# A change to a kernel

A Trainium2 kernel in raw Bass. Each change is traced through the code before it is run; then its result is given, and at the end why.

## The inputs

From the reference program:

~~~python
D_MODEL = 1024
BATCH = 1
SEQ = 512
DEPTH = 2
DEC_BATCH = 8
DEC_SEQ = 16
PAST_LEN = 512
CHUNK = 64
QBLOCK = 128
N_A = DEPTH // 2
N_B = DEPTH - N_A
H_A = 4
DK_A = D_MODEL // 2 // H_A
DV_A = D_MODEL // H_A
KD_A = H_A * DK_A
VD_A = H_A * DV_A
GATE_RANK = 16
GATE_TAU = 16.0
IN_A = 2 * KD_A + 2 * VD_A + GATE_RANK
H_B = 8
NOPE = 128
ROPE = 64
V_B = D_MODEL // H_B
VD_B = H_B * V_B
Q_LORA = 384
KV_LORA = 256
IN_B = Q_LORA + VD_B
ROPE_BASE = 10000.0
EPS = 1e-6
kernel_name = "yoco_gla_mla_streaming_step"
_drawn_inputs = setup_inputs
def setup_inputs(seed: int = 0) -> dict:
    key = jax.random.key(seed)
    ks = jax.random.split(key, 24)
    f32 = jnp.float32
    def w(k, shape, fan_in):
        return jax.random.normal(k, shape, f32) * (fan_in ** -0.5)
    def g(k, shape):
        return 1.0 + 0.05 * jax.random.normal(k, shape, f32)
    return {
        "x_prompt": jax.random.normal(ks[0], (BATCH, SEQ, D_MODEL), f32),
        "x_sample": jax.random.normal(ks[1], (DEC_BATCH, DEC_SEQ, D_MODEL), f32),
        "state_gla": jax.random.normal(ks[2], (N_A, DEC_BATCH, H_A, DK_A, DV_A), f32),
        "cache_ckv": jax.random.normal(ks[3], (DEC_BATCH, PAST_LEN, KV_LORA), f32),
        "cache_krope": jax.random.normal(ks[4], (DEC_BATCH, PAST_LEN, ROPE), f32),
        "a_norm_pre": g(ks[5], (N_A, D_MODEL)),
        "a_w_in": w(ks[6], (N_A, D_MODEL, IN_A), D_MODEL),
        "a_w_gate2": w(ks[7], (N_A, GATE_RANK, KD_A), GATE_RANK),
        "a_b_gate": 0.1 * jax.random.normal(ks[8], (N_A, KD_A), f32),
        "a_head_norm": g(ks[9], (N_A, VD_A)),
        "a_w_out": w(ks[10], (N_A, VD_A, D_MODEL), VD_A),
        "a_norm_post": g(ks[11], (N_A, D_MODEL)),
        "kv_norm": g(ks[12], (D_MODEL,)),
        "kv_w_down": w(ks[13], (D_MODEL, KV_LORA + ROPE), D_MODEL),
        "kv_latent_norm": g(ks[14], (KV_LORA,)),
        "kv_w_uk": w(ks[15], (KV_LORA, H_B * NOPE), KV_LORA),
        "kv_w_uv": w(ks[16], (KV_LORA, VD_B), KV_LORA),
        "b_norm_pre": g(ks[17], (N_B, D_MODEL)),
        "b_w_in": w(ks[18], (N_B, D_MODEL, IN_B), D_MODEL),
        "b_q_norm": g(ks[19], (N_B, Q_LORA)),
        "b_w_uq": w(ks[20], (N_B, Q_LORA, H_B * (NOPE + ROPE)), Q_LORA),
        "b_w_out": w(ks[21], (N_B, VD_B, D_MODEL), VD_B),
        "b_norm_post": g(ks[22], (N_B, D_MODEL)),
    }
def setup_inputs(seed=0):
    import zlib
    import numpy as np
    out = dict(_drawn_inputs(seed))
    spreads = {}
    factors = {}
    for name, (base, spread) in spreads.items():
        noise = np.random.default_rng([zlib.crc32(name.encode()), seed]).standard_normal(out[name].shape)
        drawn = base * np.exp(spread * noise) if base else spread * noise
        out[name] = __import__('jax').numpy.asarray(drawn.astype(out[name].dtype))
    for name, factor in factors.items():
        out[name] = (out[name] * factor).astype(out[name].dtype)
    return out
~~~

## The kernel

This version passes the check below. Parts that the changes do not touch are left out, as marked.

~~~python
import concourse.bass as bass
from concourse import mybir
from contextlib import ExitStack
P = 128
D = 1024
KD = D // P
SEQ = 512
SB, SL = 8, 16
PAST = 512
NP = SEQ // P
NT = NP + 1
TOK = NT * P
HALF = TOK // 2
HA, DK, DV = 4, 128, 256
RANK = 16
HB, NOPE, ROPE, VB = 8, 128, 64, 128
RH = ROPE // 2
QL, KL = 384, 256
KQ, KC = QL // P, KL // P
EPS = 1e-6
NEG = -float(2 ** 120)
SCALE = (NOPE + ROPE) ** -0.5
PIECE = 1024
NSTAGE = 3
NBANK = 4
def columns(sizes):
    out, at = {}, 0
    for name, n in sizes:
        out[name] = (at, at + n)
        at += n
    return out, at
CONST, NCONST = columns((("ident", P), ("mask_p", P), ("mask_s", P), ("member", SB), ("cos", NT * RH), ("sin", NT * RH)))
CONST_R, NCONST_R = columns((("cum_p", P + 2), ("cum_s", P + 2), ("early", P), ("late", P), ("ones", P), ("others", 2 * P)))
def slabs():
    def halves(w, base, gain):
        return [[(w, k, k + 4, base, 256, gain)] for k in (0, 4)]
    def nope(h):
        return ("b_w_uq", 0, KQ, h * (NOPE + ROPE), NOPE, "b_q_norm"), ("kv_w_uk", 0, KC, h * NOPE, NOPE, None)
    out = {"glr": [[("a_w_in", 0, KD, 2 * HA * DK + 2 * HA * DV, RANK, "a_norm_pre")]]}
    for h in range(HA):
        qk = [[("a_w_in", 0, KD, h * DK, DK, "a_norm_pre")], [("a_w_in", 0, KD, (HA + h) * DK, DK, "a_norm_pre")]]
        v, g = (halves("a_w_in", base + h * DV, "a_norm_pre") for base in (2 * HA * DK, 2 * HA * DK + HA * DV))
        for name, x in ((("v", h), v), (("qk", h), qk), (("g", h), g)) if h == 0 else ((("qk", h), qk), (("v", h), v), (("g", h), g)):
            out[name] = x
    for s in range(4):
        out["wo", "A", s] = halves("a_w_out", s * 256, "a_head_norm")
    out["kvc"] = halves("kv_w_down", 0, "kv_norm")
    out["kvr"] = [[("kv_w_down", 0, KD, KL, ROPE, "kv_norm")]]
    out["ql0"] = halves("b_w_in", 0, "b_norm_pre")
    out["ql1"] = [[("b_w_in", 0, KD, 256, 128, "b_norm_pre")]]
    gb = {("gb", s): halves("b_w_in", QL + s * 256, "b_norm_pre") for s in range(4)}
    uqr = [[("uq_rope", 0, KQ, h * ROPE, 4 * ROPE, "b_q_norm")] for h in (0, 4)]
    pre = {("pre", p): [list(nope(2 * p + i)) for i in range(2)] for p in range(HB // 2)}
    for name in (("gb", 3), ("gb", 2), "uqr", ("pre", 0), ("gb", 1), ("pre", 1), ("gb", 0), ("pre", 2), ("pre", 3)):
        out[name] = uqr if name == "uqr" else gb.get(name) or pre[name]
    for h in range(HB):
        out["hd", h] = [[*nope(h), ("kv_w_uv", h % 2, h % 2 + 1, (h // 2) * 2 * VB, 2 * VB, None)]]
    out["uv"] = [[("kv_w_uv", k, k + 1, 0, HB * VB, None)] for k in range(KC)]
    for s in range(4):
        out["wo", "B", s] = halves("b_w_out", s * 256, None)
    return out
SLABS = slabs()
SLAB_NO = {name: n for n, name in enumerate(SLABS)}
PIECES = [(name, j) for name, pieces in SLABS.items() for j in range(len(pieces))]
PIECE_NO = {p: n for n, p in enumerate(PIECES)}
SLAB_NAMES = list(SLABS)
def stage_counts():
    count, out = [0] * NSTAGE, []
    for n, (name, j) in enumerate(PIECES):
        for w, k0, k1, *_ in SLABS[name][j]:
            count[n % NSTAGE] += 16 * (k1 - k0 if w == "uq_rope" else 1)
        out.append(count[n % NSTAGE])
    return out
STAGE_COUNT = stage_counts()
def steps():
    out = []
    def load(name):
        out.extend(("piece", name, j) for j in range(len(SLABS[name])))
# ... lines 79 to 94 left out
        last = h + 1 == HA
# ... lines 96 to 118 left out
def project_out(out, load, ph):
# ... lines 120 to 124 left out
    for t in range(NT + 2):
# ... lines 126 to 129 left out
        if ph == "A" and 0 <= t - 1 < NT:
            out += [("rx", t - 1)]
        if t < NT:
            out += [("r", ph, t), ("keep", t) if ph == "A" else ("oy", t)]
        if ph == "A" and t == NT - 1:
            load("kvc")
            load("kvr")
def latent_layer(out, load):
    out += [("lc",), ("lcs",)]
    load("ql0")
    out += [("lr",)]
    load("ql1")
    out += [("cn",), ("och",), ("qa",), ("qas",)]
    load(("gb", 3))
    out += [("qb",), ("qs",)]
    load(("gb", 2))
    out += [("gb", 3, 0), ("cT", 0), ("cT", 1), ("gb", 3, 1), ("cT", 2), ("cT", 3), ("cT", 4)]
    load("uqr")
    out += [("gb", 2, 0)] + [("qT", t) for t in range(NT)] + [("gb", 2, 1)]
    load(("pre", 0))
    out += [("qr", 0), ("qr", 1), ("qrT", 0), ("qr", 2), ("qrT", 1), ("qr", 3), ("qrT", 2), ("qr", 4)]
    load(("gb", 1))
    out += [("qns", 0), ("wt", 0), ("qrT", 3)]
    load(("pre", 1))
    out += [("gb", 1, 0), ("qrT", 4), ("qabs", 0), ("gb", 1, 1)]
    load(("gb", 0))
    out += [("qns", 1), ("wt", 1)]
    load(("pre", 2))
    out += [("gb", 0, 0), ("qabs", 1), ("gb", 0, 1)]
    load(("pre", 3))
    out += [("qns", 2), ("wt", 2)]
    load(("hd", 0))
    out += [("ldc", 0), ("ldc", 1), ("qabs", 2), ("qns", 3), ("wt", 3)]
    load(("hd", 1))
    out += [("ct", 0), ("cr", 0), ("qn", 0), ("kh", 0), ("vh", 0), ("qabs", 3)]
    for h in range(HB):
        more = h + 1 < HB
        out += [("S", h, 0), ("S", h, 1), ("ss", h), ("cs", h), ("N", h, 0), ("N", h, 1)]
        if h:
            out += [("cx", h - 1)]
        if more:
            out += [("qn", h + 1)]
        out += [("T", h, 0), ("T", h, 1), ("st", h)]
        if more:
            out += [("kh", h + 1)]
            load(("hd", h + 2) if h + 2 < HB else "uv")
        out += [("sv", h)] if not more else []
        out += [("O", h), ("Oh", h)]
        if more:
            out += [("ct", h + 1), ("cr", h + 1)]
            if h + 2 < HB:
                out += [("ldc", h + 2)]
            if h % 2:
                out += [("vh", h // 2 + 1)]
            out += [("sv", h)]
    out += [("cx", SB - 1), ("ldk",)]
    load(("wo", "B", 0))
    out += [("so",), ("soh",)]
    load(("wo", "B", 1))
PARTS = {
    "const": ("act",), "piece": ("sp", "pool", "act", "dve"), "lds": ("sp",), "sts": ("sp",), "stp": ("sp",), "ldr": ("sp",),
    "och": ("sp",), "ldc": ("sp",), "oy": ("sp",), "keep": ("sp",), "ldk": ("sp",), "yt": ("pe", "act"), "qns": ("pe", "act", "dve"), "xn": ("act", "pool", "dve"), "xT": ("pe", "act", "dve"), "glr": ("pe", "act"),
    "z": ("pe", "dve", "act"), "ln": ("act",), "lg": ("dve",), "c": ("pe", "act"), "e": ("act",),
    "q": ("pe", "dve", "act"), "k": ("pe", "dve", "act"), "qlo": ("dve",), "klo": ("dve",),
    "v": ("pe", "act", "dve"), "vs": ("pe", "act", "dve"), "kT": ("pe", "act", "dve"), "sc": ("pe", "dve", "act"),
    "sclo": ("dve",), "gt": ("pe", "act", "dve"), "gts": ("pe", "act", "dve"), "U": ("pe", "dve", "act"),
    "Slo": ("dve",), "os": ("pe", "act", "pool", "dve"), "o": ("pe", "act", "pool", "dve"), "Us": ("pe", "dve"),
    "oT": ("pe", "act", "dve"), "y": ("pe", "act", "dve"), "ys": ("pe", "act", "dve"), "r": ("pool", "dve", "act"),
    "rx": ("pool", "dve"), "lc": ("pe", "act", "pool", "dve"), "lcs": ("pe", "act", "pool", "dve"), "lr": ("pe", "dve"),
    "cn": ("act", "dve"), "cT": ("pe", "act", "dve"), "qa": ("pe", "act", "dve"), "qas": ("pe", "act", "dve"),
    "qb": ("pe", "act", "dve"), "qs": ("pool", "dve"), "gb": ("pe", "act", "dve"),
    "qT": ("pe", "act", "dve"), "qr": ("pe", "dve"), "qrT": ("pe", "act", "dve"), "qn": ("pe", "act", "dve"),
    "wt": ("pe", "act"), "N": ("dve",), "Oh": ("act", "dve"), "cx": ("pe", "act", "dve"), "soh": ("act", "dve"), "kh": ("pe", "act", "dve"), "vh": ("pe", "act", "dve"), "qabs": ("pe", "act", "dve"),
    "S": ("pe", "dve", "act"), "T": ("pe", "act", "dve"), "O": ("pe", "dve"), "ct": ("pe", "act", "dve"),
    "cr": ("pe", "act", "dve"), "ss": ("pe", "dve", "act"), "cs": ("pool",),
    "st": ("pe", "act", "dve"), "sv": ("pe", "dve"), "so": ("pe", "dve"),
}
def parts(step):
    if step[0] == "piece" and not any(w[5] for w in SLABS[step[1]][step[2]]):
        return ("sp", "act", "dve")
    return PARTS[step[0]]
LAST_READER = {k: [e for e in p if e in ("act", "dve")][-1] for k, p in PARTS.items() if "pe" in p}
LAST_READER.update({k: "dve" for k in ("q", "k", "sc", "U")})
LAST_READER["S"] = LAST_READER["ss"] = LAST_READER["z"] = "act"
STEPS = steps()
assert len(set(STEPS)) == len(STEPS)
def count_parts():
    at = {e: {} for e in ("pe", "act", "dve", "pool")}
    for s in STEPS:
        for e in at.keys() & set(parts(s)):
            at[e][s] = len(at[e]) + 1
    return at
AT = count_parts()
def read_out(step):
    return ("dve", "r", *step[1:]) if step[0] == "yt" else (LAST_READER[step[0]], *step)
BANKED = [s for s in STEPS if "pe" in PARTS[s[0]]]
BANK_NO = {s: n for n, s in enumerate(BANKED)}
USERS = {"glr": ("glr",), "kvc": ("lcs",), "kvr": ("lr",), "ql0": ("qas",), "ql1": ("qb",), "uqr": ("qr", NT - 1), "uv": ("so",)}
for _h in range(HA):
    USERS["qk", _h], USERS["v", _h], USERS["g", _h] = ("k", _h), ("vs", _h), ("gts", _h)
for _ph in "AB":
    for _s in range(4):
        USERS["wo", _ph, _s] = ("ys", _ph, _s) if _s < 2 else ("yt", _ph, NT - 1)
for _s in range(4):
    USERS["gb", _s], USERS["pre", _s] = ("gb", _s, 1), ("wt", _s)
for _h in range(HB):
    USERS["hd", _h] = ("kh", _h) if _h % 2 else ("vh", _h // 2)
STAT = {}
# ... lines 238 to 242 left out
NSTAT = max(b for _, b in STAT.values())
UNITS = ((3, 0), (2, 1))
KEY_UNITS = ((0, 3), (1, 2))
def program(nc, dram, outs):
    fp32, fp32r = mybir.dt.float32, mybir.dt.float32r
    ALU, ACT, AX = mybir.AluOpType, mybir.ActivationFunctionType, mybir.AxisListType
    MUL, ADD, SUB = ALU.mult, ALU.add, ALU.subtract
    (y_prompt, y_sample, st_prompt, st_sample, ckv_prompt, krope_prompt, ckv_sample, krope_sample) = outs
    kept = nc.dram_tensor("kept_rows", (P, NT, D), fp32, kind="Internal").ap()
    w_dram = {n: dram[n].rearrange("(k p) n -> p k n", p=P) for n in
              ("kv_w_down", "kv_w_uk", "kv_w_uv")}
    for n in ("a_w_in", "a_w_out", "b_w_in", "b_w_uq", "b_w_out"):
        w_dram[n] = dram[n][0].rearrange("(k p) n -> p k n", p=P)
    uq_rope = w_dram["b_w_uq"].rearrange("p k (h n) -> p k h n", n=NOPE + ROPE)
    ctx = ExitStack()
    with ctx:
        def sem(name):
            return ctx.enter_context(nc.semaphore(name))
        place = [-(-nc.sbuf_base // 64) * 64]
        def sb(name, shape, dt=fp32):
            size = 4
            for n in shape[1:]:
                size *= n
            at = place[0]
            place[0] += -(-size // 32) * 32
            assert place[0] <= nc.sbuf_usable_end, (name, place[0])
            return nc.alloc_sbuf_tensor_at(name, shape, dt, offset=at)
        def pair(name, shape):
            return sb(name + "_hi", shape, fp32r), sb(name + "_lo", shape, fp32r)
        def raw(ap):
            return ap.bitcast(fp32)
        def over(ap, n):
            return ap.unsqueeze(2).to_broadcast([ap.shape[0], ap.shape[1], n])
        def times(ap, n):
            return ap.unsqueeze(1).to_broadcast([ap.shape[0], n, ap.shape[1]])
        stage = [sb(f"stage{i}", [P, PIECE]) for i in range(NSTAGE)]
        slab_at = [place[0] + 8 * PIECE * i for i in range(4)]
# ... lines 280 to 282 left out
        gain = {n: sb("gain_" + n, [P, k]) for n, k in
                (("a_norm_pre", KD), ("a_head_norm", KD), ("kv_norm", KD), ("b_norm_pre", KD), ("b_q_norm", KQ))}
# ... lines 285 to 289 left out
        junk = sb("junk", [P, D])
# ... lines 291 to 295 left out
        hat = pair("hat", [P, KD, TOK])
# ... lines 297 to 316 left out
        place[0] = z_at
# ... lines 318 to 320 left out
        place[0] = phase_at
# ... lines 322 to 332 left out
        krn = sb("krn", [P, NT, ROPE])
        thb = sb("thb", [P, 2 * TOK])
# ... lines 335 to 337 left out
        qln = flat_rows[:, 0:NT * QL].rearrange("p (t n) -> p t n", n=QL)
        gateT = flat_rows.rearrange("p (h n) -> p h n", n=TOK)
        place[0] = rows_at
        oT_lo = sb("oT_lo", [P, HB, TOK], fp32r)
        place[0] = qlT_at
        y_rows = sb("y_rows", [P, NT, D])
        place[0] = qS_at
# ... lines 345 to 347 left out
        place[0] = qS_s_at
        oS_s = sb("oS_s", [P, HB, P], fp32r)
        place[0] = temp_at
        qrn, rtmp = sb("qrn", [P, HB * ROPE]), sb("rtmp", [P, HB * ROPE])
        place[0] = temp_at
        pT = [pair(f"pT{i}", [P, TOK]) for i in range(2)]
        prob = [sb(f"prob{i}", [P, NT, P]) for i in range(2)]
        place[0] = hat_at
# ... lines 356 to 358 left out
        cn = pair("cn", [P, PAST // P, KL])
# ... lines 360 to 362 left out
        sprob = sb("sprob", [P, NT, P])
        ctxn = sb("ctxn", [P, KL])
        assert place[0] <= phase_at
        place[0] = hat_at
        xB = sb("xB", [P, NT, D])
        place[0] = slab_at[2] + 4 * PIECE
        vN_hi = sb("vN_hi", [P, NP, 2 * VB], fp32r)
        place[0] = slab_at[3] + 4 * PIECE
        vN_lo = sb("vN_lo", [P, NP, 2 * VB], fp32r)
        vN = (vN_hi, vN_lo)
        craw = []
        for i in range(2):
            place[0] = slab_at[i] + 4 * PIECE
            craw.append(sb(f"craw{i}", [P, PAST // P, KL]))
        place[0] = gate_at
        kraw = [sb(f"kraw{i}", [P, PAST // P, ROPE]) for i in range(2)]
        pb = [ctx.enter_context(nc.psum_tensor(f"bank{i}", [P, 2, 512], fp32)) for i in range(NBANK)]
        flat = [b[:, :, :].rearrange("p a n -> p (a n)") for b in pb]
        def cst(name, p=P):
            a, b = CONST[name]
            return const[0:p, a:b]
        def cst_r(name, p=P):
            a, b = CONST_R[name]
            return const_r[0:p, a:b]
        ident = cst("ident")
        def rotary_to(t, p):
            return qS[p, :, t * P:(t + 1) * P] if t < NP else qS_s[p, :, :, :].rearrange("p b h n -> p h b n")
        def rotary_from(row, t):
            v = row[0:ROPE, :].rearrange("p (h n) -> p h n", n=P)
            return v if t < NP else v.rearrange("p h (b n) -> p h b n", n=SL)
        def by_stream(x, h):
            return x.rearrange("p k b (h n) -> p k b h n", n=SL)[:, :, :, h, :]
        def S1(name, src=None, t=None):
            a, b = STAT[name]
            src = stat if src is None else src
            return src[:, a:b] if t is None else src[:, a + t:a + t + 1]
# ... lines 399 to 401 left out
        stage_in = [sem(f"stage{i}_in") for i in range(NSTAGE)]
# ... lines 403 to 406 left out
        def after(eng, who, *step):
            eng.wait_ge(done[who], AT[who][step])
        def before_bank(eng, step):
            n = BANK_NO[step]
            if n >= NBANK:
                after(eng, *read_out(BANKED[n - NBANK]))
            return pb[n % NBANK], flat[n % NBANK]
        def banks(step):
            n = BANK_NO[step] % NBANK
            return pb[n], flat[n]
        def weights(name):
            return slab[SLAB_NO[name] % 2]
        def used(name, j):
            return sum((w[2] - w[1]) * w[4] for w in SLABS[name][j])
        block = ctx.enter_context(nc.Block())
        @block.sync
        def _(sp):
            def load_piece(name, j):
                n = PIECE_NO[name, j]
                if n >= NSTAGE:
                    after(sp, "dve", "piece", *PIECES[n - NSTAGE])
                at = 0
                for w, k0, k1, c0, nc_, _g in SLABS[name][j]:
                    size = (k1 - k0) * nc_
                    if w == "uq_rope":
                        h0 = c0 // ROPE
                        for k in range(k0, k1):
                            sp.dma_start(stage[n % NSTAGE][:, at + k * nc_:at + (k + 1) * nc_].rearrange("p (h n) -> p h n", n=ROPE),
                                         uq_rope[:, k, h0:h0 + 4, NOPE:NOPE + ROPE]).then_inc(stage_in[n % NSTAGE], 16)
                    else:
                        sp.dma_start(stage[n % NSTAGE][:, at:at + size].rearrange("p (k n) -> p k n", n=nc_),
                                     w_dram[w][:, k0:k1, c0:c0 + nc_]).then_inc(stage_in[n % NSTAGE], 16)
                    at += size
            def load_x(t):
                sp.dma_start(rows[:, t, :], dram["x_prompt"][0, t * P:(t + 1) * P, :] if t < NP
                             else dram["x_sample"].rearrange("b l d -> (b l) d")).then_inc(x_in[t], 16)
# ... lines 443 to 445 left out
            sp.dma_start(const_raw[:, :], dram["const_r"]).then_inc(consts_in, 16)
            for n, g in gain.items():
                sp.dma_start(g[:, :], dram[n]).then_inc(gains_in, 16)
            load_piece(*PIECES[0])
# ... lines 450 to 453 left out
            sp.dma_start(post[:, :], dram["a_norm_post"].to_broadcast([P, D])).then_inc(post_in, 16)
            sp.dma_start(lat_gain[:, :], dram["kv_latent_norm"].unsqueeze(0).to_broadcast([P, KL])).then_inc(post_in, 16)
            for name, j in PIECES[1:2]:
                load_piece(name, j)
            for step in STEPS:
# ... lines 459 to 492 left out
                    sp.dma_start(xB[:, :, :], kept).then_inc(rest_in, 16)
                elif kind == "och":
                    after(sp, "dve", "lcs")
                    after(sp, "dve", "lr")
                    after(sp, "dve", "r", "A", NT - 1)
                    sp.dma_start(post[:, :], dram["b_norm_post"].to_broadcast([P, D])).then_inc(post_in, 16)
                    sp.dma_start(ckv_prompt[0].rearrange("(t p) n -> p t n", p=P), ckvn[:, 0:NP, :]).then_inc(latent_out, 16)
                    sp.dma_start(ckv_sample.rearrange("b l n -> (b l) n"), ckvn[:, NP, :]).then_inc(latent_out, 16)
                    sp.dma_start(krope_prompt[0].rearrange("(t p) n -> p t n", p=P), krn[:, 0:NP, :]).then_inc(latent_out, 16)
                    sp.dma_start(krope_sample.rearrange("b l n -> (b l) n"), krn[:, NP, :]).then_inc(latent_out, 16)
                elif kind == "ldc":
                    b = step[1]
                    if b < 2:
# ... lines 506 to 521 left out
        def _(pool):
            own = [0]
            def link(ins):
                own[0] += 1
                ins.then_inc(pool_own, 1)
                pool.wait_ge(pool_own, own[0])
            def rms(name, width, count, factor=1.0):
                s, r = S1(name), S1(name, stat2)
                link(pool.tensor_scalar(r, s, 1.0 / width, EPS, MUL, ADD))
                if factor == 1.0:
                    return pool.tensor_tensor(r, r, minus_half[:, 0:count], ALU.pow)
                link(pool.tensor_tensor(r, r, minus_half[:, 0:count], ALU.pow))
                return pool.tensor_scalar(r, r, factor, None, MUL)
            pool.memset(q_own[:, :, :], 0.0).then_inc(own_set, 1)
            pool.memset(glrT[:, :], 1.0).then_inc(ones_set, 1)
            link(pool.memset(minus_half[:, :], -0.5))
            pool.wait_ge(gains_in, 16 * len(gain))
            for step in STEPS:
                if "pool" not in parts(step):
                    continue
                kind = step[0]
                if kind == "piece":
                    _, name, j = step
                    n = PIECE_NO[name, j]
                    pool.wait_ge(stage_in[n % NSTAGE], STAGE_COUNT[n])
                    at = 0
                    for w, k0, k1, c0, cols, g in SLABS[name][j]:
                        if g:
                            v = stage[n % NSTAGE][:, at:at + (k1 - k0) * cols].rearrange("p (k n) -> p k n", n=cols)
                            last = pool.tensor_tensor(v, v, over(gain[g][:, k0:k1], cols), MUL)
                        at += (k1 - k0) * cols
                elif kind == "xn":
                    after(pool, "act", *step)
                    last = rms(("x", step[1]), D, 1)
# ... lines 556 to 578 left out
                elif kind == "rx":
                    after(pool, "act", "r", "A", step[1])
                    last = rms(("x1", step[1]), D, 1)
                elif kind in ("lc", "lcs"):
                    after(pool, "act", *step)
                    a, _b = STAT["lat",]
                    a, m = (a, NP) if kind == "lc" else (a + NP, 1)
                    s, r = stat[:, a:a + m], stat2[:, a:a + m]
                    link(pool.tensor_scalar(r, s, 1.0 / KL, EPS, MUL, ADD))
                    last = pool.tensor_tensor(r, r, minus_half[:, 0:m], ALU.pow)
                elif kind == "qs":
                    after(pool, "act", "qb")
                    s, r = S1(("qa",)), S1(("qa",), stat2)
                    link(pool.tensor_tensor(r, s, S1(("qb",)), ADD))
                    link(pool.tensor_scalar(r, r, 1.0 / QL, EPS, MUL, ADD))
                    last = pool.tensor_tensor(r, r, minus_half[:, 0:NT], ALU.pow)
                last.then_inc(done["pool"], 1)
                pool.wait_ge(done["pool"], AT["pool"][step])
        @block.scalar
        def _(act):
            def copy(out, in_):
                return act.activation(out, in_, ACT.Copy)
            act.wait_ge(consts_in, 32)
            for step in STEPS:
# ... lines 603 to 611 left out
                elif kind == "piece":
                    _, name, j = step
                    n = PIECE_NO[name, j]
                    if who == "sp":
                        act.wait_ge(stage_in[n % NSTAGE], STAGE_COUNT[n])
                    if name == "uv":
                        after(act, "pe", "cr", SB - 1)
# ... lines 619 to 703 left out
                elif kind == "cT":
                    t = step[1]
                    c = slice(t * P, (t + 1) * P)
                    copy(cT[0][:, :, c], bank[:, 0, 0:KL].rearrange("p (k n) -> p k n", n=P))
                    copy(krS[0:ROPE, c], bank[0:ROPE, 1, 0:P])
                    last = copy(krS[ROPE:P, c], bank[0:ROPE, 1, 0:P])
                elif kind in ("qa", "qas", "qb"):
                    m = QL - 256 if kind == "qb" else 256
                    for i, t in enumerate({"qa": range(NP), "qas": [NP], "qb": range(NT)}[kind]):
                        last = act.activation(junk[:, i * m:(i + 1) * m], row[:, i * m:(i + 1) * m], ACT.Square,
                                              accum_out=S1(("qb" if kind == "qb" else "qa",), t=t))
                elif kind == "qT":
                    t = step[1]
                    last = copy(qlT[0][:, :, t * P:(t + 1) * P], bank[:, 0, 0:QL].rearrange("p (k n) -> p k n", n=P))
                elif kind == "gb":
                    _, s, j = step
                    if s != 3:
                        after(act, "dve", "gb", s + 1, j)
                    last = act.activation(thb[:, j * TOK:(j + 1) * TOK].rearrange("p (a n) -> p a n", a=2), bank[:, :, 0:HALF], ACT.Tanh, scale=0.5)
                elif kind == "qrT":
                    t = step[1]
                    if t == 0:
                        act.wait_ge(kept_out, 16 * NT)
                    last = copy(rotary_to(t, slice(0, ROPE)), rotary_from(row, t))
                elif kind == "qn":
                    last = copy(qN[0][:, :], bank[:, 0, :])
                elif kind == "qns":
# ... lines 731 to 771 left out
        def _(dve):
            own = [0]
            def link(ins):
                own[0] += 1
                ins.then_inc(dve_own, 1)
                dve.wait_ge(dve_own, own[0])
            def tt(out, a, b, op):
                return dve.tensor_tensor(out, a, b, op)
            def low(lo, full, hi):
                return dve.tensor_tensor(lo, full, raw(hi), SUB)
            def rotate(out, src, tables, scratch):
                cos, sin = tables
                m = src.shape[1]
                t1, t2 = (scratch[:, i * m * RH:(i + 1) * m * RH].rearrange("p (m n) -> p m n", n=RH) for i in range(2))
                a, b = src[:, :, 0:RH], src[:, :, RH:ROPE]
                tt(t1, a, cos, MUL)
                link(tt(t2, b, sin, MUL))
                link(tt(out[:, :, 0:RH], t1, t2, SUB))
                tt(t1, b, cos, MUL)
                link(tt(t2, a, sin, MUL))
                return tt(out[:, :, RH:ROPE], t1, t2, ADD)
            dve.wait_ge(consts_in, 32)
            for step in STEPS:
# ... lines 795 to 907 left out
                elif kind == "rx":
                    t = step[1]
                    last = dve.tensor_scalar(rows[:, t, :], x1[:, t, :], S1(("x1", t), stat2), None, MUL)
                elif kind in ("lc", "lcs"):
                    dve.wait_ge(state_out, 16 * HA)
                    dve.wait_ge(final_out, 16 * HA)
                    for i, t in enumerate(range(NP) if kind == "lc" else [NP]):
                        last = dve.scalar_tensor_tensor(ckvn[:, t, :], row[:, i * KL:(i + 1) * KL], S1(("lat",), stat2, t), lat_gain[:, :], MUL, MUL)
                elif kind == "lr":
                    v = bank[:, 0, 0:NT * ROPE].rearrange("p (t n) -> p t n", n=ROPE)
                    last = rotate(krn[:, :, :], v, [cst(n).rearrange("p (t n) -> p t n", n=RH) for n in ("cos", "sin")],
                                  thb)
                elif kind == "cn":
                    last = low(cn_s[1][:, :], ckvn[:, NP, :], cn_s[0][:, :])
                elif kind == "cT":
                    t = step[1]
                    c = slice(t * P, (t + 1) * P)
                    low(cT[1][:, :, c], bank[:, 0, 0:KL].rearrange("p (k n) -> p k n", n=P), cT[0][:, :, c])
                    last = low(krL[:, c], bank[0:ROPE, 1, 0:P], krS[0:ROPE, c])
                elif kind in ("qa", "qas", "qb"):
                    c = slice(256, QL) if kind == "qb" else slice(0, 256)
                    m = c.stop - c.start
                    t = {"qa": slice(0, NP), "qas": slice(NP, NT), "qb": slice(0, NT)}[kind]
                    n = t.stop - t.start
                    last = dve.tensor_copy(qln[:, t, c], row[:, 0:n * m].rearrange("p (t n) -> p t n", n=m))
                elif kind == "qs":
                    for t in range(NT):
                        last = dve.tensor_scalar(qln[:, t, :], qln[:, t, :], S1(("qa",), stat2, t), None, MUL)
                elif kind == "qT":
                    t = step[1]
                    c = slice(t * P, (t + 1) * P)
                    last = low(qlT[1][:, :, c], bank[:, 0, 0:QL].rearrange("p (k n) -> p k n", n=P), qlT[0][:, :, c])
                elif kind == "gb":
                    _, s, j = step
# ... lines 942 to 974 left out
                    last = dve.tensor_scalar(S1(("S", h, u), stat2), S1(("S", h, u)), -SCALE, None, MUL)
# ... lines 976 to 1017 left out
        def _(pe):
            def mm3(out, a, b, first, last):
                pe.matmul(out, a[0], b[0], start=first, stop=False)
                pe.matmul(out, a[0], b[1], start=False, stop=False)
                return pe.matmul(out, a[1], b[0], start=False, stop=last)
            def cut(pair_, *idx):
                return tuple(x[idx] for x in pair_)
            A_ = slice(None)
            def natural(row, name, tiles, cols, kts, src):
                w = [x[:, 0:kts * cols].rearrange("p (k n) -> p k n", n=cols) for x in weights(name)]
                for i, t in enumerate(tiles):
                    for k in range(kts):
                        last = mm3(row[:, i * cols:(i + 1) * cols], cut(src, A_, k, slice(t * P, (t + 1) * P)) if src else outT(k, t),
                                   cut(w, A_, k), k == 0, k == kts - 1)
                return last
            def outT(k, t):
                return qS[:, k, t * P:(t + 1) * P] if t < NP else oS_s[:, k, :], oT_lo[:, k, t * P:(t + 1) * P]
            def ready(name):
                after(pe, "dve", "piece", name, len(SLABS[name]) - 1)
            for step in STEPS:
                if "pe" not in parts(step):
                    continue
                kind = step[0]
# ... lines 1041 to 1126 left out
                elif kind == "yt":
                    _, ph, t = step
                    for i, s in enumerate((2, 3)):
                        ready(("wo", ph, s))
                        last = natural(bank[:, 0, i * 256:(i + 1) * 256], ("wo", ph, s), [t], 256, KD, hat if ph == "A" else None)
                elif kind in ("lc", "lcs"):
                    ready("kvc")
                    after(pe, "dve", "xT", "B", NT - 1)
                    last = natural(row, "kvc", range(NP) if kind == "lc" else [NP], KL, KD, hat)
                elif kind == "lr":
                    ready("kvr")
                    last = natural(row, "kvr", range(NT), ROPE, KD, hat)
                elif kind == "cT":
                    t = step[1]
                    after(pe, "dve", "lr")
                    for c in range(KC):
                        pe.transpose(bank[:, 0, c * P:(c + 1) * P], ckvn[:, t, c * P:(c + 1) * P], ident)
                    last = pe.transpose(bank[0:ROPE, 1, 0:P], krn[:, t, :], ident)
                elif kind in ("qa", "qas"):
                    ready("ql0")
                    last = natural(row, "ql0", range(NP) if kind == "qa" else [NP], 256, KD, hat)
                elif kind == "qb":
                    ready("ql1")
                    last = natural(row, "ql1", range(NT), QL - 256, KD, hat)
                elif kind == "qT":
                    t = step[1]
                    after(pe, "dve", "qs")
                    for k in range(KQ):
                        last = pe.transpose(bank[:, 0, k * P:(k + 1) * P], qln[:, t, k * P:(k + 1) * P], ident)
                elif kind == "gb":
                    _, s, j = step
                    ready(("gb", s))
# ... lines 1159 to 1286 left out
_INS = ["x_prompt", "x_sample", "state_gla", "cache_ckv", "cache_krope", "a_norm_pre", "a_w_in", "a_w_gate2", "a_b_gate",
        "a_head_norm", "a_w_out", "a_norm_post", "kv_norm", "kv_w_down", "kv_latent_norm", "kv_w_uk", "kv_w_uv",
        "b_norm_pre", "b_w_in", "b_q_norm", "b_w_uq", "b_w_out", "b_norm_post"]
_GAINS = ["a_norm_pre", "a_head_norm", "kv_norm", "b_norm_pre", "b_q_norm"]
_OUTS = [(1, SEQ, D), (SB, SL, D), (1, 1, HA, DK, DV), (1, SB, HA, DK, DV), (1, SEQ, KL), (1, SEQ, ROPE), (SB, SL, KL), (SB, SL, ROPE)]
# ... lines 1292 to 1294 left out
    before = (i[:, None] <= i[None, :]).astype(np.float32)
# ... lines 1296 to 1306 left out
    row = np.ones((P, 1), np.float32)
# ... lines 1308 to 1312 left out
def kernel(**inputs):
# ... lines 1314 to 1323 left out
    for name, a in data.items():
        arrays[f"in_{name}_dram"] = a
        dram[name] = nc.dram_tensor(f"in_{name}_dram", a.shape, _mybir.dt.from_np(a.dtype), kind="ExternalInput").ap()
    outs = [nc.dram_tensor(f"out_{i}_dram", shape, _mybir.dt.float32, kind="ExternalOutput").ap() for i, shape in enumerate(_OUTS)]
# ... lines 1328 to 1331 left out
~~~

## The check

Each version is built for the chip and then run in the instruction-level simulator with its race detector on. The run must end, and the outputs must be finite and agree with the reference within bounds. A version can fail by a data race, a semaphore race, a deadlock, NaN or inf, wrong values, a read of memory that it has not written, or a refusal by the build. The simulator fills memory that was never written with NaN and refuses most reads of bytes that still belong to an earlier tile. The race detector takes semaphore waits and drains, with what follows from them, as order. Queue order serves between TensorE's matmuls and transposes, except in the row-tile case below; on another engine it does not order a compute instruction's write after an earlier compute instruction's read, whatever the distance. It also counts as data races, when nothing orders them, two engines on one PSUM bank and 32-partition quadrant, reads included; two matmuls from different row tiles of one tiling mode into one bank and quadrant; and two Pool instructions in which different Q7 cores both read or both write the same 16 partitions, the cores being counted from each operand's start partition. A wait on an engine's compute instruction covers its earlier compute instructions. Most reads of SBUF or PSUM bytes last written under another tensor's name are refused, padding included.

## Change 1, to the kernel above

~~~diff
--- before.py
+++ after.py
@@ -45,13 +45,12 @@
     for s in range(4):
         out["wo", "A", s] = halves("a_w_out", s * 256, "a_head_norm")
     out["kvc"] = halves("kv_w_down", 0, "kv_norm")
-    out["kvr"] = [[("kv_w_down", 0, KD, KL, ROPE, "kv_norm")]]
     out["ql0"] = halves("b_w_in", 0, "b_norm_pre")
-    out["ql1"] = [[("b_w_in", 0, KD, 256, 128, "b_norm_pre")]]
+    out["kq"] = [[("kv_w_down", k, k + 4, KL, ROPE, "kv_norm"), ("b_w_in", k, k + 4, 256, QL - 256, "b_norm_pre")] for k in (0, 4)]
     gb = {("gb", s): halves("b_w_in", QL + s * 256, "b_norm_pre") for s in range(4)}
     uqr = [[("uq_rope", 0, KQ, h * ROPE, 4 * ROPE, "b_q_norm")] for h in (0, 4)]
     pre = {("pre", p): [list(nope(2 * p + i)) for i in range(2)] for p in range(HB // 2)}
-    for name in (("gb", 3), ("gb", 2), "uqr", ("pre", 0), ("gb", 1), ("pre", 1), ("gb", 0), ("pre", 2), ("pre", 3)):
+    for name in (("gb", 3), ("gb", 2), "uqr", ("gb", 1), ("pre", 0), ("pre", 1), ("gb", 0), ("pre", 2), ("pre", 3)):
         out[name] = uqr if name == "uqr" else gb.get(name) or pre[name]
     for h in range(HB):
         out["hd", h] = [[*nope(h), ("kv_w_uv", h % 2, h % 2 + 1, (h // 2) * 2 * VB, 2 * VB, None)]]
@@ -133,54 +132,54 @@
             out += [("r", ph, t), ("keep", t) if ph == "A" else ("oy", t)]
         if ph == "A" and t == NT - 1:
             load("kvc")
-            load("kvr")
 def latent_layer(out, load):
     out += [("lc",), ("lcs",)]
     load("ql0")
-    out += [("lr",)]
-    load("ql1")
-    out += [("cn",), ("och",), ("qa",), ("qas",)]
+    load("kq")
+    out += [("qa",), ("qas",)]
     load(("gb", 3))
-    out += [("qb",), ("qs",)]
+    out += [("kq",), ("kqs",), ("cn",), ("och",), ("qs",)]
     load(("gb", 2))
     out += [("gb", 3, 0), ("cT", 0), ("cT", 1), ("gb", 3, 1), ("cT", 2), ("cT", 3), ("cT", 4)]
     load("uqr")
     out += [("gb", 2, 0)] + [("qT", t) for t in range(NT)] + [("gb", 2, 1)]
+    load(("gb", 1))
+    out += [("qr", 0), ("qr", 1), ("qrT", 0), ("qr", 2), ("gb", 1, 0), ("qrT", 1), ("qr", 3), ("qrT", 2), ("qr", 4)]
     load(("pre", 0))
-    out += [("qr", 0), ("qr", 1), ("qrT", 0), ("qr", 2), ("qrT", 1), ("qr", 3), ("qrT", 2), ("qr", 4)]
-    load(("gb", 1))
-    out += [("qns", 0), ("wt", 0), ("qrT", 3)]
+    out += [("gb", 1, 1), ("qrT", 3), ("qns", 0), ("wt", 0)]
     load(("pre", 1))
-    out += [("gb", 1, 0), ("qrT", 4), ("qabs", 0), ("gb", 1, 1)]
     load(("gb", 0))
-    out += [("qns", 1), ("wt", 1)]
+    out += [("qrT", 4), ("qabs", 0), ("qns", 1), ("wt", 1)]
     load(("pre", 2))
-    out += [("gb", 0, 0), ("qabs", 1), ("gb", 0, 1)]
+    out += [("gb", 0, 0), ("qabs", 1), ("qns", 2), ("wt", 2), ("ldc", 0), ("ldc", 1), ("gb", 0, 1)]
     load(("pre", 3))
-    out += [("qns", 2), ("wt", 2)]
     load(("hd", 0))
-    out += [("ldc", 0), ("ldc", 1), ("qabs", 2), ("qns", 3), ("wt", 3)]
+    out += [("qabs", 2), ("ct", 0), ("cr", 0), ("qns", 3), ("wt", 3)]
     load(("hd", 1))
-    out += [("ct", 0), ("cr", 0), ("qn", 0), ("kh", 0), ("vh", 0), ("qabs", 3)]
+    out += [("qn", 0), ("kh", 0), ("qabs", 3)]
     for h in range(HB):
         more = h + 1 < HB
         out += [("S", h, 0), ("S", h, 1), ("ss", h), ("cs", h), ("N", h, 0), ("N", h, 1)]
         if h:
             out += [("cx", h - 1)]
+        else:
+            out += [("vh", 0)]
         if more:
-            out += [("qn", h + 1)]
+            out += [("qn", h + 1), ("kh", h + 1)]
         out += [("T", h, 0), ("T", h, 1), ("st", h)]
-        if more:
-            out += [("kh", h + 1)]
-            load(("hd", h + 2) if h + 2 < HB else "uv")
-        out += [("sv", h)] if not more else []
-        out += [("O", h), ("Oh", h)]
         if more:
             out += [("ct", h + 1), ("cr", h + 1)]
             if h + 2 < HB:
                 out += [("ldc", h + 2)]
+        else:
+            out += [("sv", h)]
+            load("uv")
+        out += [("O", h), ("Oh", h)]
+        if h + 2 < HB:
+            load(("hd", h + 2))
             if h % 2:
                 out += [("vh", h // 2 + 1)]
+        if more:
             out += [("sv", h)]
     out += [("cx", SB - 1), ("ldk",)]
     load(("wo", "B", 0))
@@ -195,9 +194,9 @@
     "sclo": ("dve",), "gt": ("pe", "act", "dve"), "gts": ("pe", "act", "dve"), "U": ("pe", "dve", "act"),
     "Slo": ("dve",), "os": ("pe", "act", "pool", "dve"), "o": ("pe", "act", "pool", "dve"), "Us": ("pe", "dve"),
     "oT": ("pe", "act", "dve"), "y": ("pe", "act", "dve"), "ys": ("pe", "act", "dve"), "r": ("pool", "dve", "act"),
-    "rx": ("pool", "dve"), "lc": ("pe", "act", "pool", "dve"), "lcs": ("pe", "act", "pool", "dve"), "lr": ("pe", "dve"),
+    "rx": ("pool", "dve"), "lc": ("pe", "act", "pool", "dve"), "lcs": ("pe", "act", "pool", "dve"),
     "cn": ("act", "dve"), "cT": ("pe", "act", "dve"), "qa": ("pe", "act", "dve"), "qas": ("pe", "act", "dve"),
-    "qb": ("pe", "act", "dve"), "qs": ("pool", "dve"), "gb": ("pe", "act", "dve"),
+    "kq": ("pe", "act", "dve"), "kqs": ("pe", "act", "dve"), "qs": ("pool", "dve"), "gb": ("pe", "act", "dve"),
     "qT": ("pe", "act", "dve"), "qr": ("pe", "dve"), "qrT": ("pe", "act", "dve"), "qn": ("pe", "act", "dve"),
     "wt": ("pe", "act"), "N": ("dve",), "Oh": ("act", "dve"), "cx": ("pe", "act", "dve"), "soh": ("act", "dve"), "kh": ("pe", "act", "dve"), "vh": ("pe", "act", "dve"), "qabs": ("pe", "act", "dve"),
     "S": ("pe", "dve", "act"), "T": ("pe", "act", "dve"), "O": ("pe", "dve"), "ct": ("pe", "act", "dve"),
@@ -224,7 +223,7 @@
     return ("dve", "r", *step[1:]) if step[0] == "yt" else (LAST_READER[step[0]], *step)
 BANKED = [s for s in STEPS if "pe" in PARTS[s[0]]]
 BANK_NO = {s: n for n, s in enumerate(BANKED)}
-USERS = {"glr": ("glr",), "kvc": ("lcs",), "kvr": ("lr",), "ql0": ("qas",), "ql1": ("qb",), "uqr": ("qr", NT - 1), "uv": ("so",)}
+USERS = {"glr": ("glr",), "kvc": ("lcs",), "ql0": ("qas",), "kq": ("kqs",), "uqr": ("qr", NT - 1), "uv": ("so",)}
 for _h in range(HA):
     USERS["qk", _h], USERS["v", _h], USERS["g", _h] = ("k", _h), ("vs", _h), ("gts", _h)
 for _ph in "AB":
@@ -416,6 +415,15 @@
             return pb[n], flat[n]
         def weights(name):
             return slab[SLAB_NO[name] % 2]
+        def spot(n, i):
+            name, j = PIECES[n]
+            _w, k0, k1, _c0, cols, _g = SLABS[name][j][i]
+            if name == "kq":
+                wide = sum(w[4] for w in SLABS[name][j])
+                at = sum(w[4] for w in SLABS[name][j][:i])
+                return stage[n % NSTAGE][:, 0:(k1 - k0) * wide].rearrange("p (k n) -> p k n", n=wide)[:, :, at:at + cols]
+            at = sum((w[2] - w[1]) * w[4] for w in SLABS[name][j][:i])
+            return stage[n % NSTAGE][:, at:at + (k1 - k0) * cols].rearrange("p (k n) -> p k n", n=cols)
         def used(name, j):
             return sum((w[2] - w[1]) * w[4] for w in SLABS[name][j])
         block = ctx.enter_context(nc.Block())
@@ -425,18 +433,15 @@
                 n = PIECE_NO[name, j]
                 if n >= NSTAGE:
                     after(sp, "dve", "piece", *PIECES[n - NSTAGE])
-                at = 0
-                for w, k0, k1, c0, nc_, _g in SLABS[name][j]:
-                    size = (k1 - k0) * nc_
+                for i, (w, k0, k1, c0, cols, _g) in enumerate(SLABS[name][j]):
+                    to = spot(n, i)
                     if w == "uq_rope":
                         h0 = c0 // ROPE
                         for k in range(k0, k1):
-                            sp.dma_start(stage[n % NSTAGE][:, at + k * nc_:at + (k + 1) * nc_].rearrange("p (h n) -> p h n", n=ROPE),
+                            sp.dma_start(to[:, k, :].rearrange("p (h n) -> p h n", n=ROPE),
                                          uq_rope[:, k, h0:h0 + 4, NOPE:NOPE + ROPE]).then_inc(stage_in[n % NSTAGE], 16)
                     else:
-                        sp.dma_start(stage[n % NSTAGE][:, at:at + size].rearrange("p (k n) -> p k n", n=nc_),
-                                     w_dram[w][:, k0:k1, c0:c0 + nc_]).then_inc(stage_in[n % NSTAGE], 16)
-                    at += size
+                        sp.dma_start(to, w_dram[w][:, k0:k1, c0:c0 + cols]).then_inc(stage_in[n % NSTAGE], 16)
             def load_x(t):
                 sp.dma_start(rows[:, t, :], dram["x_prompt"][0, t * P:(t + 1) * P, :] if t < NP
                              else dram["x_sample"].rearrange("b l d -> (b l) d")).then_inc(x_in[t], 16)
@@ -493,7 +498,7 @@
                     sp.dma_start(xB[:, :, :], kept).then_inc(rest_in, 16)
                 elif kind == "och":
                     after(sp, "dve", "lcs")
-                    after(sp, "dve", "lr")
+                    after(sp, "dve", "kqs")
                     after(sp, "dve", "r", "A", NT - 1)
                     sp.dma_start(post[:, :], dram["b_norm_post"].to_broadcast([P, D])).then_inc(post_in, 16)
                     sp.dma_start(ckv_prompt[0].rearrange("(t p) n -> p t n", p=P), ckvn[:, 0:NP, :]).then_inc(latent_out, 16)
@@ -544,12 +549,9 @@
                     _, name, j = step
                     n = PIECE_NO[name, j]
                     pool.wait_ge(stage_in[n % NSTAGE], STAGE_COUNT[n])
-                    at = 0
-                    for w, k0, k1, c0, cols, g in SLABS[name][j]:
+                    for i, (w, k0, k1, c0, cols, g) in enumerate(SLABS[name][j]):
                         if g:
-                            v = stage[n % NSTAGE][:, at:at + (k1 - k0) * cols].rearrange("p (k n) -> p k n", n=cols)
-                            last = pool.tensor_tensor(v, v, over(gain[g][:, k0:k1], cols), MUL)
-                        at += (k1 - k0) * cols
+                            last = pool.tensor_tensor(spot(n, i), spot(n, i), over(gain[g][:, k0:k1], cols), MUL)
                 elif kind == "xn":
                     after(pool, "act", *step)
                     last = rms(("x", step[1]), D, 1)
@@ -587,7 +589,7 @@
                     link(pool.tensor_scalar(r, s, 1.0 / KL, EPS, MUL, ADD))
                     last = pool.tensor_tensor(r, r, minus_half[:, 0:m], ALU.pow)
                 elif kind == "qs":
-                    after(pool, "act", "qb")
+                    after(pool, "act", "kqs")
                     s, r = S1(("qa",)), S1(("qa",), stat2)
                     link(pool.tensor_tensor(r, s, S1(("qb",)), ADD))
                     link(pool.tensor_scalar(r, r, 1.0 / QL, EPS, MUL, ADD))
@@ -707,11 +709,12 @@
                     copy(cT[0][:, :, c], bank[:, 0, 0:KL].rearrange("p (k n) -> p k n", n=P))
                     copy(krS[0:ROPE, c], bank[0:ROPE, 1, 0:P])
                     last = copy(krS[ROPE:P, c], bank[0:ROPE, 1, 0:P])
-                elif kind in ("qa", "qas", "qb"):
-                    m = QL - 256 if kind == "qb" else 256
-                    for i, t in enumerate({"qa": range(NP), "qas": [NP], "qb": range(NT)}[kind]):
-                        last = act.activation(junk[:, i * m:(i + 1) * m], row[:, i * m:(i + 1) * m], ACT.Square,
-                                              accum_out=S1(("qb" if kind == "qb" else "qa",), t=t))
+                elif kind in ("qa", "qas", "kq", "kqs"):
+                    a = ROPE if kind[0] == "k" else 0
+                    m = QL - 256 if kind[0] == "k" else 256
+                    for i, t in enumerate([NP] if kind[-1] == "s" else range(NP)):
+                        last = act.activation(junk[:, i * 256:i * 256 + m], row[:, i * 256 + a:i * 256 + a + m], ACT.Square,
+                                              accum_out=S1(("qb" if kind[0] == "k" else "qa",), t=t))
                 elif kind == "qT":
                     t = step[1]
                     last = copy(qlT[0][:, :, t * P:(t + 1) * P], bank[:, 0, 0:QL].rearrange("p (k n) -> p k n", n=P))
@@ -913,10 +916,6 @@
                     dve.wait_ge(final_out, 16 * HA)
                     for i, t in enumerate(range(NP) if kind == "lc" else [NP]):
                         last = dve.scalar_tensor_tensor(ckvn[:, t, :], row[:, i * KL:(i + 1) * KL], S1(("lat",), stat2, t), lat_gain[:, :], MUL, MUL)
-                elif kind == "lr":
-                    v = bank[:, 0, 0:NT * ROPE].rearrange("p (t n) -> p t n", n=ROPE)
-                    last = rotate(krn[:, :, :], v, [cst(n).rearrange("p (t n) -> p t n", n=RH) for n in ("cos", "sin")],
-                                  thb)
                 elif kind == "cn":
                     last = low(cn_s[1][:, :], ckvn[:, NP, :], cn_s[0][:, :])
                 elif kind == "cT":
@@ -924,12 +923,16 @@
                     c = slice(t * P, (t + 1) * P)
                     low(cT[1][:, :, c], bank[:, 0, 0:KL].rearrange("p (k n) -> p k n", n=P), cT[0][:, :, c])
                     last = low(krL[:, c], bank[0:ROPE, 1, 0:P], krS[0:ROPE, c])
-                elif kind in ("qa", "qas", "qb"):
-                    c = slice(256, QL) if kind == "qb" else slice(0, 256)
-                    m = c.stop - c.start
-                    t = {"qa": slice(0, NP), "qas": slice(NP, NT), "qb": slice(0, NT)}[kind]
+                elif kind in ("qa", "qas", "kq", "kqs"):
+                    t = slice(NP, NT) if kind[-1] == "s" else slice(0, NP)
                     n = t.stop - t.start
-                    last = dve.tensor_copy(qln[:, t, c], row[:, 0:n * m].rearrange("p (t n) -> p t n", n=m))
+                    v = row[:, 0:n * 256].rearrange("p (t n) -> p t n", n=256)
+                    if kind[0] == "q":
+                        last = dve.tensor_copy(qln[:, t, 0:256], v)
+                    else:
+                        link(rotate(krn[:, t, :], v[:, :, 0:ROPE],
+                                    [cst(c).rearrange("p (t n) -> p t n", n=RH)[:, t, :] for c in ("cos", "sin")], thb))
+                        last = dve.tensor_copy(qln[:, t, 256:QL], v[:, :, ROPE:ROPE + QL - 256])
                 elif kind == "qs":
                     for t in range(NT):
                         last = dve.tensor_scalar(qln[:, t, :], qln[:, t, :], S1(("qa",), stat2, t), None, MUL)
@@ -1024,11 +1027,11 @@
                 return tuple(x[idx] for x in pair_)
             A_ = slice(None)
             def natural(row, name, tiles, cols, kts, src):
-                w = [x[:, 0:kts * cols].rearrange("p (k n) -> p k n", n=cols) for x in weights(name)]
+                w = [x[:, :].rearrange("p (j m) -> p j m", m=PIECE)[:, :, 0:4 * cols].rearrange("p j (k n) -> p j k n", n=cols) for x in weights(name)]
                 for i, t in enumerate(tiles):
                     for k in range(kts):
-                        last = mm3(row[:, i * cols:(i + 1) * cols], cut(src, A_, k, slice(t * P, (t + 1) * P)) if src else outT(k, t),
-                                   cut(w, A_, k), k == 0, k == kts - 1)
+                        last = mm3(row[:, i * 256:i * 256 + cols], cut(src, A_, k, slice(t * P, (t + 1) * P)) if src else outT(k, t),
+                                   cut(w, A_, k // 4, k % 4), k == 0, k == kts - 1)
                 return last
             def outT(k, t):
                 return qS[:, k, t * P:(t + 1) * P] if t < NP else oS_s[:, k, :], oT_lo[:, k, t * P:(t + 1) * P]
@@ -1133,21 +1136,18 @@
                     ready("kvc")
                     after(pe, "dve", "xT", "B", NT - 1)
                     last = natural(row, "kvc", range(NP) if kind == "lc" else [NP], KL, KD, hat)
-                elif kind == "lr":
-                    ready("kvr")
-                    last = natural(row, "kvr", range(NT), ROPE, KD, hat)
                 elif kind == "cT":
                     t = step[1]
-                    after(pe, "dve", "lr")
+                    after(pe, "dve", "kqs")
                     for c in range(KC):
                         pe.transpose(bank[:, 0, c * P:(c + 1) * P], ckvn[:, t, c * P:(c + 1) * P], ident)
                     last = pe.transpose(bank[0:ROPE, 1, 0:P], krn[:, t, :], ident)
                 elif kind in ("qa", "qas"):
                     ready("ql0")
                     last = natural(row, "ql0", range(NP) if kind == "qa" else [NP], 256, KD, hat)
-                elif kind == "qb":
-                    ready("ql1")
-                    last = natural(row, "ql1", range(NT), QL - 256, KD, hat)
+                elif kind in ("kq", "kqs"):
+                    ready("kq")
+                    last = natural(row, "kq", [NP] if kind == "kqs" else range(NP), ROPE + QL - 256, KD, hat)
                 elif kind == "qT":
                     t = step[1]
                     after(pe, "dve", "qs")
~~~

### Trace

1. The diff, in order.
- `slabs()`: `kvr` and `ql1` become one two-piece slab `kq`; `gb 1` moves ahead of `pre 0`. Slab parity, piece numbers and stage slots shift.
- `steps()`: `lr`, `qb` become `kq`, `kqs`; `cn`, `och`, `cT`, `qr`, `ldc`, `ct`, `vh`, `kh` and `uv` move. The bank rotation changes.
- `PARTS` and `USERS`: entries for `kq` and `kqs`.
- `spot`: stage views for SP and Pool; `kq` pieces interleave 64 and 128 columns.
- `och`, `cT` and Pool `qs` wait on `kqs`.
- ACT squares: blocks of stride 256, offset 64 for kq.
- DVE: the rotation moves into `kq`/`kqs`, with scratch `thb`.
- `natural`: weights viewed as [j, k, n] with stride PIECE; output stride 256.

2. Are the `kq` piece and its DMA legal? Each piece has k1-k0 = 4 and wide = 64+128 = 192, so 768 of 1024 floats are used. `spot(n,0)` takes columns 0:64 and `spot(n,1)` takes 64:192 of each k. `used` gives 4*64 + 4*128 = 768. `STAGE_COUNT` adds 16 for each of the two entries, which matches two `then_inc(..., 16)`. For `uq_rope`, k0 is 0, so `to[:, k, :]` with k in 0..2 covers the former bytes. Closed by `spot`.

3. Do `natural` and its weights agree? For 256 columns, 4*cols = 1024 and k=5 gives j=1, k%4=1, the same float 1280 as before. For kq, k=5 reads float 1024+192. The line that places piece 1 in the slab is left out. The output for i=3 is 768:960. It stays inside bank half 1 (512:1024) and does not cross 2 KiB.

4. Do the statistics and the rotation cover their data? ACT `kq` writes STAT `qb` for t 0..3 and `kqs` for t=4. Pool `qs` waits for ACT `kqs`, and the two are ordered on ACT. DVE `kq` has src.shape[1] = 4, so t1 is `thb[0:128]` and t2 is `thb[128:256]`. `kqs` uses `thb[0:32]` and `thb[32:64]`. The final `link` only waits for completion before the copy of qln. In the first half of the rotation, `tt(t1...)` and then `link(tt(t2...))` wait for the later one, and such a wait covers earlier instructions of that engine. Internally sound.

5. Who else touches `thb`? ACT `gb` writes `thb[:, j*TOK:(j+1)*TOK]`, so `("gb",3,0)` writes floats 0:640, over that scratch. Its guard is `if s != 3: after(act, "dve", "gb", s + 1, j)`, so for s=3 it adds no wait. What orders it after the DVE rotation?
- Before the change, the banked order was lr, qa, qas, qb, (gb,3,0). With NBANK = 4, PE `gb 3 0` waits for the reader of the step four back, `lr`, whose LAST_READER is dve. ACT waits for PE, so the scratch was finished.
- After it, the order is qa, qas, kq, kqs, (gb,3,0). Four back is `qa`. PE waits only for DVE `qa`, which comes before both DVE `kq` and DVE `kqs`.

6. Does another wait fill the gap? `ready(("gb",3))` waits for DVE piece (gb,3),1, and `load(("gb",3))` is placed before `("kq",)`, so that count lies before the rotations. Between them stands `load(("gb",2))`. SP waits there for DVE pieces n-3: piece (gb,2),0 takes kq piece 1 and piece (gb,2),1 takes (gb,3),0, both ahead of DVE `kq`. Pool `qs` comes before that piece but waits for ACT `kqs`, not DVE. The USERS entry for the slab two before, kq, is a `kqs` step; its wait stands in omitted ACT lines. LAST_READER for kqs is dve, but that reader gates only the bank of the step four later than kqs, namely `("gb",3,1)`. The ACT body of `cn` is omitted; its source is ckvn, finished at DVE `lcs`, and the printed lines give no wait on `kqs` there. DVE `kqs` reads t1 and t2 while ACT Tanh may write the same floats. On the printed lines nothing orders the two: a race on SBUF.

7. Does the parity shift bring a second fault? Before: kvc=17, gb 3=21, pre 2=28, pre 3=29, hd 0=30, uv=38. After: gb 0=26, pre 2=27, pre 3=28, hd 0=29, uv=37. `weights` takes number % 2. So pre 3 moves to slab 0, and uv moves to slab 1. `craw` lies in the second halves of `slab_at[0]` and `[1]`, and `vN` in those of `[2]` and `[3]`. The allocation line of `slab` is omitted; four consecutive places and two hi/lo pairs point to slab 0 being places 0 and 1.

8. With that layout, `ldc 0` and `ldc 1` are now issued before `("gb",0,1)` and before `load(("pre",3))`. gb 0 (26) is in slab 0 and has two pieces, its second one under craw. pre 3 (28) also has two pieces in slab 0 and is converted after those DMAs are issued. The SP wait for b < 2 is omitted. A wait on an earlier step such as wt 2 would leave PE `gb 0 1` or the pre 3 conversion unordered against the DMA; a wait on wt 3 would instead deadlock SP.

9. At the end, `load("uv")` now stands before `("O",7)`. uv=37 has two pieces, and the second falls on vN's half. `after(act, "pe", "cr", SB - 1)` covers PE's reads of craw and kraw, not those of vN in PE `O 7`. PE `O 7` would read vN with uv already written or being written. This also depends on the slab layout, but agrees in kind with step 8.

10. Are the new engine operands legal? Pool touches only SBUF stage and gains. DVE reads `v[:, :, 0:ROPE]` from PSUM as one tensor input beside a table in SBUF, as `rotate` needs. The ACT output is SBUF junk, at most 896 of 1024 floats. Nothing here is refused.

11. Weighing. The earliest fault is the `thb` scratch: losing `lr` as the step four banks back removes the order between the DVE rotation and ACT's `gb 3 0`. It shows as a missing order, whatever the timing. The parity faults come later; they could show as stale or foreign data, or a hang, if the earlier race were absent. The forecast is a data race. The reservation is a wait in an omitted ACT line.

Verdict before the run: it fails with a data race (chance of passing: 5 in 100).

### Result

The version failed with a data race.

~~~text
RaceCondition: Single-core race (core 0)
WRITE(thb_117) without proper synchronization with prior op READ(thb_117) which is DVE instruction #294, but this WRITE is only synchronized with DVE instructions through #288.
Prior Instruction I-2789 : DVE TensorTensor wait:S[vector_own]>=54 out=[dt.float32@krn_116_set+32:[[320, 128], [64, 4], [1, 32]]] in=[dt.float32@thb_117_set:[[1280, 128], [1, 128]], dt.float32@thb_117_set+128:[[1280, 128], [1, 128]]] op=AluOpType.add  update:S[vector_own]++1
Current Instruction I-1455 : ACT Activation wait:S[tensor_done]>=94 out=[dt.float32@thb_117_set:[[1280, 128], [1, 640]]] in=[dt.float32@bank1_set:[[1024, 128], [512, 2], [1, 320]], 0, 0.5, 0] func=ActivationFunctionType.Tanh  update:S[scalar_done]++1
~~~

## Trying a fix

Steps 5 and 6 found this: DVE's kq rotation reads thb+0 and thb+128 (I-2789), and ACT's Tanh for gb 3 0 (I-1455) overwrites floats 0:640, with DVE covered only through #288. The parity faults of steps 7 to 9 are mended too.

~~~diff
--- before.py
+++ after.py
@@ -365,12 +365,12 @@
         place[0] = hat_at
         xB = sb("xB", [P, NT, D])
-        place[0] = slab_at[2] + 4 * PIECE
+        place[0] = slab_at[0] + 4 * PIECE
         vN_hi = sb("vN_hi", [P, NP, 2 * VB], fp32r)
-        place[0] = slab_at[3] + 4 * PIECE
+        place[0] = slab_at[1] + 4 * PIECE
         vN_lo = sb("vN_lo", [P, NP, 2 * VB], fp32r)
         vN = (vN_hi, vN_lo)
         craw = []
         for i in range(2):
-            place[0] = slab_at[i] + 4 * PIECE
+            place[0] = slab_at[2 + i] + 4 * PIECE
             craw.append(sb(f"craw{i}", [P, PAST // P, KL]))
         place[0] = gate_at
@@ -721,5 +721,7 @@
                 elif kind == "gb":
                     _, s, j = step
-                    if s != 3:
+                    if s == 3:
+                        after(act, "dve", "kqs")
+                    else:
                         after(act, "dve", "gb", s + 1, j)
                     last = act.activation(thb[:, j * TOK:(j + 1) * TOK].rearrange("p (a n) -> p a n", a=2), bank[:, :, 0:HALF], ACT.Tanh, scale=0.5)
~~~

DVE kqs precedes gb 3 0 and needs nothing from it, so the ACT wait orders both rotations without a cycle. Swapping craw and vN likely puts craw over pre 2 and uv, whose ACT piece waits for cr 7, and vN over pre 3 and wo B 0, converted after cx 7. No space is added. The risk is the slab layout, the left-out ldc wait and other left-out waits that fitted the old order. Chance of passing: 70 in 100.

The patched version passed the check.

The run confirms that the patched version passes; the patched version was not run on a chip. The `kqs` wait cures the race and gives up the overlap of the Tanh of `gb 3 0` with the DVE rotations and `qln` copies. A scratch of its own for `rotate` would be another cure. The cause calls the parity faults found; they rest on a guess at the left-out slab layout, and no run tested the swap alone.

## Why change 1 failed

The rule is from the check: order between engines comes from semaphore waits and drains, with what follows from them. Before the change, PE's bank wait on DVE `lr` finished the rotation before `("gb", 3, 0)`, and ACT inherited that order through its wait on PE; no wait was written for `thb` itself. The Trainium skill's architecture page says engines run in parallel and unsynchronised access is a real hazard, so a chip could get a corrupted `krn` on an unlucky schedule; not run.

The trace in hindsight. The forecast was right. Steps 5 and 6 decided it, and both hold. Step 6 names `kqs` as the reader; the message names the `kq` call, and both lay unordered. Two slips did not matter: step 1 lists `cT` among the steps that move, though its line in `steps()` is unchanged, and the 896 floats of step 10 hold for the `kq` squares only, since the `qa` squares reach float 1024 of `junk`.

The message settles the doubt about omitted ACT waits: none reaches the read in `kq`. Steps 7 to 9 rested on the omitted slab layout, and step 8 on an omitted SP wait. The patch leaves that SP wait and the step order as they were and ran to the end, so the deadlock that step 8 ties to a wait on `wt 3` is ruled out. The patched version moves `craw` to places 2 and 3 and `vN` to places 0 and 1. If slab 0 is places 0 and 1, `gb 0` and `pre 3` no longer lie over `craw`, nor `uv` over `vN`. No run had the `thb` wait without this swap, so the suspected second fault is neither shown nor refuted.

To carry over. When banked steps are removed, merged or reordered, recompute which step lies NBANK back for each later one, and check every scratch buffer whose only order came through that bank wait. When slab numbers shift, recheck buffers placed inside a fixed slab.
